# A change to a kernel

A Trainium2 kernel in raw Bass. Each change is traced through the code before it is run; then its result is given, and at the end why.

## The inputs

From the reference program:

~~~python
D_MODEL = 1024
BATCH = 1
SEQ = 512
DEPTH = 2
DEC_BATCH = 1
DEC_SEQ = 32
PAST_LEN = 1024
CHUNK = 64
POOL_WINDOWS = (2, 4, 8, 16)
POOL_GROUPS = len(POOL_WINDOWS)
POOL_WIDTH = D_MODEL // 2
POOL_GD = POOL_WIDTH // POOL_GROUPS
POOL_BUF = max(POOL_WINDOWS) - 1
RET_HEADS = 4
RET_DK = D_MODEL // 8
RET_DV = D_MODEL // 8
RET_WIDTH = RET_HEADS * RET_DV
N_BRANCH = 2
IN_WIDTH = POOL_WIDTH + 4 * RET_WIDTH + N_BRANCH * D_MODEL
D_FF = ((8 * D_MODEL // 3 + 127) // 128) * 128
N_MOD = 9
ROPE_BASE = 10000.0
EPS = 1e-6
kernel_name = "hybrid_pool_retention_streaming_step"
F32 = jnp.float32
_drawn_inputs = setup_inputs
def setup_inputs(seed: int = 0) -> dict:
    key = jax.random.key(seed)
    ks = jax.random.split(key, 24)
    D = D_MODEL
    def nrm(k, shape, s):
        return jax.random.normal(k, shape, jnp.float32) * s
    return {
        "x_prompt": nrm(ks[0], (BATCH, SEQ, D), 1.0),
        "x_sample": nrm(ks[1], (DEC_BATCH, DEC_SEQ, D), 1.0),
        "c_prompt": nrm(ks[2], (BATCH, D), 1.0),
        "c_sample": nrm(ks[3], (DEC_BATCH, D), 1.0),
        "cache_pool": nrm(ks[4], (DEPTH, DEC_BATCH, POOL_BUF, POOL_WIDTH), 1.0),
        "state_ret": nrm(ks[5], (DEPTH, DEC_BATCH, RET_HEADS, RET_DK, RET_DV), 0.3),
        "w_ada": nrm(ks[6], (DEPTH, D, N_MOD * D), 0.5 * D ** -0.5),
        "b_ada": nrm(ks[7], (DEPTH, N_MOD * D), 0.01),
        "norm_g": 1.0 + nrm(ks[8], (DEPTH, 3, D), 0.1),
        "w_up1": nrm(ks[9], (DEPTH, D, 2 * D_FF), D ** -0.5),
        "w_down1": nrm(ks[10], (DEPTH, D_FF, D), D_FF ** -0.5),
        "w_up2": nrm(ks[11], (DEPTH, D, 2 * D_FF), D ** -0.5),
        "w_down2": nrm(ks[12], (DEPTH, D_FF, D), D_FF ** -0.5),
        "w_in": nrm(ks[13], (DEPTH, D, IN_WIDTH), D ** -0.5),
        "pool_map": nrm(ks[14], (DEPTH, POOL_GROUPS, POOL_GD, POOL_GD), POOL_GD ** -0.5),
        "pool_scale": 1.0 + nrm(ks[15], (DEPTH, POOL_WIDTH), 0.1),
        "w_pool_out": nrm(ks[16], (DEPTH, POOL_WIDTH, D), POOL_WIDTH ** -0.5),
        "ret_gn": 1.0 + nrm(ks[17], (DEPTH, RET_WIDTH), 0.1),
        "w_ret_out": nrm(ks[18], (DEPTH, RET_WIDTH, D), RET_WIDTH ** -0.5),
        "w_o": nrm(ks[19], (DEPTH, D, D), D ** -0.5),
        "final_g": 1.0 + nrm(ks[20], (D,), 0.1),
    }
def setup_inputs(seed=0):
    import zlib
    import numpy as np
    out = dict(_drawn_inputs(seed))
    spreads = {}
    factors = {'ret_gn': 3.525}
    for name, (base, spread) in spreads.items():
        noise = np.random.default_rng([zlib.crc32(name.encode()), seed]).standard_normal(out[name].shape)
        drawn = base * np.exp(spread * noise) if base else spread * noise
        out[name] = __import__('jax').numpy.asarray(drawn.astype(out[name].dtype))
    for name, factor in factors.items():
        out[name] = (out[name] * factor).astype(out[name].dtype)
    return out
~~~

## The kernel

This version passes the check below. Parts that the changes do not touch are left out, as marked.

~~~python
from contextlib import ExitStack
import numpy as np
import concourse.bass as bass
from concourse import mybir
ALU = mybir.AluOpType
ACT = mybir.ActivationFunctionType
F32 = mybir.dt.float32
F32R = mybir.dt.float32r
P = 128
D = 1024
TP, TS = 512, 32
T = TP + TS
HT = T // 2
KD = D // P
DEPTH = 2
FF = 2816
HK = FF // P // 2
HEADS, DK = 4, 128
GROUPS, HALO = 4, 15
# ... lines 20 to 26 left out
CHUNKS = 6
# ... lines 28 to 32 left out
R_B, R_N, R_PS, R_GN, R_FG, R_ALL = 0, 72, 96, 100, 104, 112
R_CACHE = HALO * GROUPS
K_ID, K_ONE, K_EPS, K_COS, K_SIN = 0, 128, 256, 258, 258 + T
# ... lines 36 to 38 left out
K_ZETAS = K_ZETA + HEADS * JB
K_GBLK = K_ZETAS + HEADS
K_INV = K_GBLK + HEADS
# ... lines 42 to 47 stand in the diff
       ("head", 2), ("w", 1), ("norm", 1), ("split", 2), ("win", 3), ("g", 0), ("mean", 2), ("map", 0),
       ("var", 2), ("w", 0), ("head", 3), ("w", 1), ("gate", 0), ("norm", 2), ("split", 3), ("g", 1), ("ret", 0),
       ("mean", 3), ("w", 0), ("map", 1), ("var", 3), ("w", 1), ("norm", 3), ("gate", 1), ("ret", 1))
SLOTS = {}
for step_ in MID:
# ... lines 53 to 63 stand in the diff
    def __init__(self, start=0):
        self.n = start
# ... lines 66 to 71 left out
def trunk_kernel(nc, x_prompt, x_sample, c_prompt, c_sample, cache_pool, state_ret, w_ada, b_ada,
# ... lines 73 to 76 left out
    with ctx:
        def sb(name, shape, dt=F32, stack=ctx):
            return stack.enter_context(nc.sbuf_tensor(name, [P, *shape], dt))
        def sem(name):
            return ctx.enter_context(nc.semaphore(name))
# ... lines 82 to 88 left out
        vec_t = sb("vec_t", [DEPTH * R_ALL])
        cache_t = sb("cache_t", [DEPTH * R_CACHE])
        c_silu = sb("c_silu", [2 * KD])
        c_by = sb("c_by", [KD, 2])
# ... lines 93 to 100 left out
        with ExitStack() as st:
            rows_in = sb("rows_in", [DEPTH, 2, P], stack=st)
# ... lines 103 to 108 stand in the diff
            ada_acc = [sb(f"ada_acc{n}", [2, 512], stack=st) for n in range(2)]
        with ExitStack() as st:
            q = sb("q", [HEADS, T], stack=st)
            with ExitStack() as st2:
                k = sb("k", [HEADS, T], stack=st2)
                v = sb("v", [TOK, HEADS * DK], stack=st2)
                yp_hi, yp_lo = sb("yp_hi", [GROUPS, T], F32R, st2), sb("yp_lo", [GROUPS, T], F32R, st2)
                with ExitStack() as st3:
                    masked = sb("masked", [2, TP], stack=st3)
                    kz = sb("kz", [TOK, DK], stack=st3)
                    pf = sb("pf", [2, PW], stack=st3)
                    win = [sb(f"win{n}", [PW], stack=st3) for n in range(2)]
                    first = sb("first", [16], stack=st3)
                    gn_hi, gn_lo = sb("gn_hi", [T], F32R, st3), sb("gn_lo", [T], F32R, st3)
                    masked_s = sb("masked_s", [TS], stack=st3)
                    q_xi = sb("q_xi", [TS], stack=st3)
                    pool_rows = sb("pool_rows", [2, 512], stack=st3)
                m_hi, m_lo = sb("m_hi", [KD // 2, T], F32R, st2), sb("m_lo", [KD // 2, T], F32R, st2)
            ry_hi, ry_lo = sb("ry_hi", [HEADS, T], F32R, st), sb("ry_lo", [HEADS, T], F32R, st)
        acc = ctx.enter_context(nc.psum_tensor("acc", [P, 4, 512], F32))
        ps_mod = ctx.enter_context(nc.psum_tensor("ps_mod", [P, 512], F32))
        ps_misc = ctx.enter_context(nc.psum_tensor("ps_misc", [P, 512], F32))
        ps_sum = ctx.enter_context(nc.psum_tensor("ps_sum", [P, 2, 512], F32))
        ident = const[:, K_ID:K_ID + P]
# ... lines 133 to 136 left out
        rows_landed = sem("rows_landed")
        x_landed = sem("x_landed")
        raw_landed = [sem(f"raw_landed{p}") for p in range(2)]
# ... lines 140 to 146 stand in the diff
        c_ready = sem("c_ready")
        ones_ok = sem("ones_ok")
# ... lines 149 to 151 left out
        rows_copied = sem("rows_copied")
        c_ok = sem("c_ok")
        row_copied = sem("row_copied")
# ... lines 155 to 191 left out
            return prod[:, n % 2, :, :].rearrange("p a t -> p (a t)")
        def map_tile(g):
# ... lines 194 to 199 stand in the diff
            for r0, r1, t in ((R_B, R_N, b_ada[layer:layer + 1, :].rearrange("a (k f) -> (a k) f", f=P)),
                              (R_N, R_PS, norm_g[layer, :, :].rearrange("a (k f) -> (a k) f", f=P)),
                              (R_PS, R_GN, pool_scale[layer:layer + 1, :].rearrange("a (k f) -> (a k) f", f=P)),
                              (R_GN, R_FG, ret_gn[layer:layer + 1, :].rearrange("a (k f) -> (a k) f", f=P)),
                              (R_FG, R_ALL, final_g.rearrange("(k f) -> k f", f=P))):
                eng.dma_start(rows_in[r0:r1, layer, 0, :], t).then_inc(landed, 16)
            eng.dma_start(rows_in[0:R_CACHE, layer, 1, :],
                          cache_pool[layer, 0].rearrange("t (g f) -> (t g) f", f=P)).then_inc(landed, 16)
        block = ctx.enter_context(nc.Block())
        def tallies(count):
            return [Tally() for _ in range(count)]
        @block.sync
# ... lines 212 to 220 stand in the diff
                for dst, src in (first_part, second_part):
                    sp.dma_start(dst, src).then_inc(raw_landed[p], 16)
# ... lines 223 to 236 left out
            def ffn(layer, w_up, w_down, begun=0):
                for half in range(2):
                    for n in range(HK):
                        if half or n >= begun:
                            up((half + n) % 2, w_up, layer, half * HK + n)
# ... lines 242 to 255 stand in the diff
                sp.dma_start(s_old[:, :, :], state_ret.rearrange("l a h p n -> p l (a h) n")[:, layer])\
                    .then_inc(s_landed, 16)
                for kind, n in MID:
                    slot = SLOTS.get((kind, n))
# ... lines 260 to 286 left out
            for layer in range(DEPTH):
                layer_loads(layer)
            for t in range(TOK):
                sp.wait_ge(out_copied, t + 1)
                if t < JB:
                    sp.dma_start(y_prompt[0, t * P:(t + 1) * P, :], y_out[:, t % 2, :]).then_inc(out_done[t % 2], 16)
                else:
                    sp.dma_start(y_sample[0], y_out[0:TS, t % 2, :]).then_inc(out_done[t % 2], 16)
            sp.wait_ge(out_done[0], 16 * 3)
            sp.wait_ge(out_done[1], 16 * 2)
        @block.gpsimd
        def _(pool):
# ... lines 299 to 311 left out
            def turn(first=False, last=False):
                for n in range(KD if first else KD - 1):
                    square_part(n)
                if not first:
# ... lines 316 to 318 left out
                if not first:
# ... lines 320 to 337 left out
            def bring(layer, stage):
                for l, c in moved(layer, stage):
                    for kp in range(4):
                        slot = ada.n % RING
                        pool.wait_ge(ada_used, ada.at(1 - RING))
                        pool.dma_start(ada_raw[slot][:, :, :], ada_source(l, c, kp)).then_inc(ada_landed[slot], 16)
# ... lines 344 to 354 left out
        def _(pe):
# ... lines 356 to 358 left out
            mm = pe.matmul
# ... lines 360 to 367 left out
            def product(out, ws, xs, nk, ready=None):
                for kk in range(nk):
                    if ready is not None and kk in (0, nk - 1):
                        pe.wait_ge(u_ready, ready + (2 * kk if kk else 2 * nk - 4))
                    for n, (a, b) in enumerate(((0, 0), (0, 1), (1, 0))):
                        last = mm(out, ws(a, kk), xs(b, kk), start=(kk == 0 and n == 0),
# ... lines 374 to 381 left out
            def unit_half(p, hf, bank, follow=False, second=False):
                w = w_view(p, "p (b k n) -> p b k n", SLOT, b=2, k=KD)
                take(bank)
                if follow:
                    for kk in range(KD):
# ... lines 387 to 390 left out
                        for b in range(2):
                            for n, (c, d) in enumerate(((0, 0), (0, 1), (1, 0))):
                                last = mm(acc[:, 2 * bank + b, 0:HT], w[c][:, b, kk, :],
# ... lines 394 to 403 left out
            def block_unit(p, place=None):
                begin_unit()
                w = w_view(p, "p (b k n) -> p b k n", SLOT, b=2, k=KD)
                for hf in range(2):
# ... lines 408 to 412 left out
                    if place is not None:
                        mods(place[0], place[1] + hf)
            def mods(todo, place):
                n, behind = divmod(place - LATE - 3, 4)
                if behind or not 0 <= n < len(todo):
                    return
                ada.step(4)
                pe.wait_ge(ada_used, ada.at())
                c = todo[n][1]
                for g in range(2):
                    for b in range(4):
                        last = mm(mod_cols(c // CHUNKS, (c % CHUNKS) * 4 + b, 1)[:, 0, g:g + 1],
# ... lines 425 to 443 stand in the diff
                                     ident[0:2, 0:2], is_transpose=True, start=True, stop=True)
                last.then_inc(rows_turned, 1)
                ada.step(DIRECT)
            def column_sum(kk, *hfs):
                pe.wait_ge(sq_split, squares.at(1))
                squares.step()
                for hf in hfs:
                    for b, part in enumerate((h_hi, h_lo)):
                        last = mm(ps_sum[:, hf, 0:HT], ones[:, :], part[:, kk, cols(hf)],
                                  start=(kk == 0 and b == 0), stop=(kk == KD - 1 and b == 1))
# ... lines 454 to 459 stand in the diff
                take(p)
                for b in range(JB):
                    pe.matmul(acc[:, 2 * p, b * P:(b + 1) * P], x_in[:, b, kk * P:(kk + 1) * P], ident,
# ... lines 463 to 492 stand in the diff
                    u_first = u_t.at(1)
                    u_t.step(2 * HK)
                    for n in range(KD):
                        begin_unit()
                        w = w_view((half + 1 + n) % 2, "p (k n) -> p k n", HK * P, k=HK)
                        take(n % 2)
                        for hf in range(2):
                            last = product(acc[:, 2 * (n % 2) + hf, 0:HT], lambda a, kk: w[a][:, kk, :],
                                           parts(u_hi, u_lo, hf), HK,
# ... lines 502 to 508 left out
                        mods(todo, place + n)
            def head(hd):
# ... lines 511 to 513 left out
                for b in range(JB):
                    pe.matmul(acc[:, 0, b * P:(b + 1) * P], k[:, hd, b * P:(b + 1) * P], ident,
                              is_transpose=True, start=True, stop=True)
                done(0, pe.matmul(acc[0:TS, 1, 0:P], k[:, hd, TP:T], ident, is_transpose=True, start=True, stop=True))
                bank = (ps_mod, ps_misc)
# ... lines 519 to 521 left out
                def values(b):
                    mask_t.step()
                    pe.wait_ge(masked_ok, mask_t.at())
                    pe.matmul(ps_sum[:, 0, b * P:TP], v[:, b, own], masked[:, b % 2, 0:TP - b * P],
# ... lines 526 to 540 left out
                pe.matmul(ps_sum[0:TS, 1, 0:TS], k[:, hd, TP:T], q[:, hd, TP:T], start=True, stop=True)\
# ... lines 542 to 545 left out
                pe.matmul(ps_sum[:, 1, 64:64 + TS], v[0:TS, JB, own], masked_s[0:TS, :], start=True, stop=False)
                pe.matmul(ps_sum[:, 1, 64:64 + TS], s_old[:, hd, :], q_xi[:, :], start=False, stop=True)\
# ... lines 548 to 563 left out
            def middle():
# ... lines 565 to 608 left out
                for mh in range(2):
# ... lines 610 to 623 left out
                    def outs(i):
                        for e in range(2):
                            begin_unit()
                            w = w_view(e, "p (k n) -> p k n", 4 * 256, k=4)
                            for b in range(2):
# ... lines 629 to 640 left out
                                for kk in range(4):
                                    if kk == 3:
                                        pe.wait_ge(side_ready, side_t.at())
                                    for hf in range(2):
                                        for n, (c, d) in enumerate(((0, 0), (0, 1), (1, 0))):
                                            last = mm(acc[:, 2 * b + hf, 0:HT], w[c][:, kk, b * P:(b + 1) * P],
                                                      (m_hi, m_lo)[d][:, kk, cols(hf)],
                                                      start=(kk == 0 and n == 0), stop=(kk == 3 and n == 2))
                                done(b, last)
# ... lines 650 to 660 stand in the diff
                ffn(moved(layer, 2))
            column_sum(KD - 1, 1)
            for t in range(TOK):
# ... lines 664 to 671 left out
                for kk in range(KD):
                    last = pe.matmul(acc[0:rows, 2 * p + kk // 4, (kk % 4) * P:(kk % 4 + 1) * P],
                                     x[:, kk, t * P:t * P + rows], ident, is_transpose=True, start=True, stop=True)
                done(p, last)
        @block.scalar
        def _(act):
# ... lines 678 to 685 left out
            act.dma_start(const[:, 0:K_COS], consts[:, 0:K_COS]).then_inc(ident_in, 16)
            act.dma_start(x_in[:, 0:JB, :], x_prompt[0].rearrange("(b p) f -> p b f", p=P)).then_inc(x_landed, 16)
# ... lines 688 to 697 stand in the diff
                act.activation(w_hi[p][:, :], raw[p][:, :], ACT.Copy).then_inc(w_rounded, 1)
                lands[p].step()
# ... lines 700 to 709 left out
            def norm_root(hf):
                norms.step()
                act.wait_ge(sums_ready, norms.at())
                act.activation(rstd[:, hf * HT:(hf + 1) * HT], ps_sum[:, hf, 0:HT], ACT.Sqrt, scale=1.0 / D, bias=eps)\
                    .then_inc(root_ok, 1)
            def round_h(s, q):
                kk, half = q % KD, q // KD
                to = scaled_x(q)
                scale_t.step()
                act.wait_ge(scaled, scale_t.at())
                for a, b, g in own_spans(half):
                    last = act.activation(h_hi[:, kk, a:b], to[:, a - half * HT:b - half * HT], ACT.Identity,
                                          bias=coef[:, s, 0, kk, g:g + 1], scale=1.0)
                if kk % 2:
                    for a, b, g in own_spans(half):
                        part = to[:, a - half * HT:b - half * HT]
                        last = act.activation(part, part, ACT.Identity, bias=coef[:, s, 0, kk, g:g + 1], scale=1.0)
                last.then_inc(h_rounded, 1)
# ... lines 728 to 730 left out
            def turn(s, first=False):
                if not first:
                    last_square(0)
# ... lines 734 to 765 stand in the diff
                    square(n, (acc_free[p], pairs[p].at(1)))
            def ffn(s, last_stage):
                def swish(p):
                    wait_group(p)
                    act.activation(acted[:, p, 0, :], acc[:, 2 * p, 0:HT], ACT.Silu).then_inc(acted_ok, 1)
                for half in range(2):
                    for n in range(HK):
                        if half == 0 and n == 0:
                            for q in range(KD, 2 * KD):
                                round_h(s, q)
# ... lines 776 to 779 left out
                            split(0)
# ... lines 781 to 784 left out
                        if n:
                            split((half + n + 1) % 2)
                        for hf in range(2):
                            swish(hf)
                    split(half)
                    for n in range(KD - half):
# ... lines 791 to 793 left out
                        if not (half == 1 and last_stage and n >= KD - 2):
                            split((half + 1 + n) % 2)
            def middle():
                def head(hd):
                    wait_group(0)
                    for b in range(JB):
                        act.activation(kz[:, b, :], acc[:, 0, b * P:(b + 1) * P], ACT.Copy,
                                       scale=const[:, K_ZETA + hd * JB + b:K_ZETA + hd * JB + b + 1])
                    act.activation(kz[0:TS, JB, :], acc[0:TS, 1, 0:P], ACT.Copy,
# ... lines 803 to 805 left out
                    act.activation(q[:, hd, 0:TP], ps_sum[:, 0, :], ACT.Copy)
                    act.activation(q[:, hd, TP:T], ps_sum[:, 1, 64:64 + TS], ACT.Copy).then_inc(y_copied, 1)
# ... lines 808 to 813 left out
                for kind, n in MID:
                    if kind == "w":
                        split(n)
                    if kind in ("split", "mean"):
                        gn_t.step()
                    if kind == "qk":
                        if n >= 2:
                            act.wait_ge(gn_split, gn_t.at())
                        for hf in range(2):
                            wait_group(hf)
                            z = tmp[:, hf, :].rearrange("p (a t) -> p a t", a=2)
                            act.activation(z[64:128], acc[0:64, 2 * hf:2 * hf + 2, 0:HT], ACT.Copy)
                            act.activation(z[0:64], acc[64:128, 2 * hf:2 * hf + 2, 0:HT], ACT.Copy)\
                                .then_inc(swapped, 1)
                    elif kind == "v":
                        for t in range(TOK):
                            p, rows = (n * TOK + t) % 2, (P if t < JB else TS)
                            wait_group(p)
                            act.activation(v[0:rows, t, n * 256:(n + 1) * 256], acc[0:rows, 2 * p, 0:256], ACT.Copy)\
                                .then_inc(acc_free[p], 1)
                    elif kind == "pool":
# ... lines 835 to 846 left out
                        for s in range(2):
                            last = act.activation(pool_rows[0:HALO, s, n * 256:(n + 1) * 256],
                                                  ps_misc[0:HALO, s * 256:(s + 1) * 256], ACT.Copy)
# ... lines 850 to 855 left out
                    elif kind == "map":
                        for e in range(2):
                            wait_group(e)
                            act.activation(halves(map_tile(2 * n + e)), pair_banks(e), ACT.Copy,
                                           scale=vec_t[:, bass.ds(layer_of[0] * R_ALL + (R_PS + 2 * n + e), 1)])\
# ... lines 861 to 871 left out
                    elif kind == "g":
                        for hf in range(2):
# ... lines 874 to 877 left out
                            act.activation(acted[:, hf, :, :], pair_banks(hf), ACT.Silu).then_inc(acc_free[hf], 1)
                gated_t.step(2)
                act.wait_ge(gated, gated_t.at())
                for mh in range(2):
                    def gate_out(i):
# ... lines 883 to 886 left out
                        split(0)
                        for hf in range(2):
                            wait_group(hf)
                        split(1)
# ... lines 891 to 894 left out
                    def outs(i):
                        for e in range(2):
# ... lines 897 to 901 left out
                            split(e)
# ... lines 903 to 906 left out
            for layer in range(DEPTH):
# ... lines 908 to 912 left out
                if layer == 0:
                    act.wait_ge(const_in, 16)
# ... lines 915 to 920 stand in the diff
                act.wait_ge(tails_out, layer * 32 + 64)
            last_square(0)
# ... lines 923 to 925 left out
            for t in range(TOK):
# ... lines 927 to 930 left out
                act.activation(y_out[0:rows, p, :].rearrange("p (b n) -> p b n", b=2), acc[0:rows, 2 * p:2 * p + 2, :],
                               ACT.Copy).then_inc(out_copied, 1)
            act.wait_ge(tails_out, 32 * DEPTH + 32)
            for p in range(2):
                act.wait_ge(s_out[p], 64 * DEPTH + 32)
        @block.vector
        def _(dve):
            unit, ada, pair0, pair1, norms, h_t, odd_t, rounded_t, u_t, swap_t, tails, mask_t, sc_t, y_t, \
                gn_t, sq_t, sums_t, gated_t, steps, chunk = tallies(20)
# ... lines 940 to 955 left out
            def split(p):
                dve.wait_ge(w_rounded, unit.at(1))
                dve.tensor_tensor(w_lo[p][:, :], raw[p][:, :], f(w_hi[p][:, :]), ALU.subtract).then_inc(w_split, 1)
                unit.step()
            def ada_rows(todo, place):
                n, kp = divmod(place, 4)
                if n >= len(todo):
                    return
                slot, to = ada.n % RING, ada_acc[n % 2]
                dve.wait_ge(ada_landed[slot], 16 * (ada.n // RING + 1 - (DIRECT - slot + RING - 1) // RING))
                if kp == 0 and chunk.n >= 2:
                    dve.wait_ge(mods_summed, chunk.at(-1))
                if kp:
                    dve.wait_ge(ada_used, ada.n)
                for e in range(2):
                    for g in range(2):
                        by = c_by[:, 2 * kp + e, g:g + 1]
                        if kp == 0 and e == 0:
                            step(dve.tensor_scalar(to[:, g, :], ada_raw[slot][:, e, :], by, None, ALU.mult))
# ... lines 975 to 977 left out
                        last = dve.scalar_tensor_tensor(to[:, g, :], ada_raw[slot][:, e, :], by, to[:, g, :],
                                                        ALU.mult, ALU.add)
                        if e and g:
                            last.then_inc(ada_used, 1)
                        else:
                            step(last)
                ada.step()
                if kp == 3:
# ... lines 986 to 993 stand in the diff
                    step(dve.tensor_tensor(mod_s[:, j:j + n, g], mod_cols(s, j, n)[:, :, g],
                                           vec_t[:, layer * R_ALL + R_B + 24 * s + j:layer * R_ALL + R_B + 24 * s + j + n],
                                           ALU.add))
                settled()
            def shift_scale(s, layer):
                bias_of(s, layer, 0, 2 * KD)
                o = layer * R_ALL + R_N + KD * s
                step(dve.tensor_copy(coef[:, s, 0, :, :], mod_s[:, 0:KD, :]))
                for g in range(2):
                    step(dve.scalar_tensor_tensor(coef[:, s, 1, :, g], mod_s[:, KD:2 * KD, g], 1.0,
                                                  vec_t[:, o:o + KD], ALU.add, ALU.mult))
                settled()
            def gate_of(s, layer):
                bias_of(s, layer, 2 * KD, KD)
# ... lines 1008 to 1018 stand in the diff
                step(dve.reciprocal(rstd[:, cols(hf)], rstd[:, cols(hf)]))
                settled()
            def make_h(s, half, after=None):
                def scale(q):
                    for a, b, g in own_spans(half):
                        last = dve.scalar_tensor_tensor(scaled_x(q)[:, a - half * HT:b - half * HT], x[:, q % KD, a:b],
                                                        coef[:, s, 1, q % KD, g:g + 1], rstd[:, a:b],
                                                        ALU.mult, ALU.mult)
                    last.then_inc(scaled, 1)
                q0 = half * KD
                if half:
                    dve.wait_ge(h_ready[0], h_t.at())
                scale(q0)
                for q in range(q0, q0 + KD, 2):
                    if q >= 4:
                        dve.wait_ge(h_ready[1], odd_t.at(q // 2 - 1))
                    scale(q + 1)
                    if q + 2 < q0 + KD:
                        if q >= 2:
                            dve.wait_ge(h_ready[0], h_t.at())
                        scale(q + 2)
                    h_t.step()
                    rounded_t.step()
                    dve.wait_ge(h_rounded, rounded_t.at())
                    rounded_t.step()
                    kk = q % KD
                    for a, b, g in own_spans(half):
                        last = dve.scalar_tensor_tensor(h_lo[:, kk, a:b], scaled_x(q)[:, a - half * HT:b - half * HT],
                                                        coef[:, s, 0, kk, g:g + 1], f(h_hi[:, kk, a:b]),
                                                        ALU.add, ALU.subtract)
                    last.then_inc(h_ready[0], 1)
                    if after is not None:
                        after(q)
                if half:
                    odd_t.step(KD)
                    dve.wait_ge(h_ready[1], odd_t.at())
            def half_x(hf, s):
                dve.wait_ge(acc_ready[1], pair1.at(1))
                pair1.step()
                for h, a, b, c, g in PARTS:
                    if h == hf:
                        last = dve.scalar_tensor_tensor(x[:, KD - 1, c:c + b - a], acc[:, 2 + hf, a:b],
                                                        coef[:, s, 2, KD - 1, g:g + 1], x[:, KD - 1, c:c + b - a],
                                                        ALU.mult, ALU.add)
                last.then_inc(acc_free[1], 1)
            def split_second():
                dve.wait_ge(w_rounded, unit.at(1))
                n = SLOT // 2
                dve.tensor_tensor(w_lo[1][:, 0:n], raw[1][:, 0:n], f(w_hi[1][:, 0:n]), ALU.subtract)\
                    .then_inc(second_begun, 1)
                dve.tensor_tensor(w_lo[1][:, n:SLOT], raw[1][:, n:SLOT], f(w_hi[1][:, n:SLOT]), ALU.subtract)\
# ... lines 1070 to 1089 stand in the diff
                dve.wait_ge(acc_ready[p], pairs[p].at(1))
                pairs[p].step()
                for hf, a, b, c, g in PARTS:
                    last = dve.scalar_tensor_tensor(x[:, n, c:c + b - a], acc[:, 2 * p + hf, a:b],
                                                    coef[:, s, 2, n, g:g + 1], x[:, n, c:c + b - a],
                                                    ALU.mult, ALU.add)
# ... lines 1096 to 1110 stand in the diff
                    u_t.step()
                    dve.wait_ge(acted_ok, u_t.at())
# ... lines 1113 to 1116 left out
                    two_parts(u_hi[:, n, cols(hf)], u_lo[:, n, cols(hf)], prod[:, p, 0, :], u_ready)
                def early(q):
# ... lines 1119 to 1136 stand in the diff
                        if n:
                            split((half + n + 1) % 2)
                        for hf in range(2):
                            evict(n, hf, hf)
                            due(todo, place + 2 * n + hf)
                    place += 2 * HK
                    split(half)
                    for n in range(KD - half):
                        update_x(n, n % 2, s)
                        if not (half == 1 and last_stage and n >= KD - 2):
                            split((half + 1 + n) % 2)
                        due(todo, place + n)
                due(todo, place + KD - 1)
                while sets_due:
                    coefficients()
            def due(todo, place):
                if sets_due and place % 4 == 3:
                    coefficients()
                ada_rows(todo, place)
            def window_means(g, b):
# ... lines 1157 to 1160 left out
                step(dve.tensor_tensor(first[:, :], src[:, HALO:HALO + 16],
# ... lines 1162 to 1166 left out
                step(dve.tensor_tensor(other[:, 0:16], first[:, :], pf[:, b, HALO:HALO + 16], ALU.subtract))
                settled()
                two_parts(yp_hi[:, g, :], yp_lo[:, g, :], other[:, 0:T], yp_ready)
            def head(hd, layer):
                for b in range(JB):
# ... lines 1172 to 1174 left out
                    dve.tensor_tensor(masked[:, b % 2, 0:n], const[:, K_MASK + hd * TP:K_MASK + hd * TP + n],
                                      (ps_mod, ps_misc)[b % 2][:, 0:n], ALU.mult).then_inc(masked_ok, 1)
                sc_t.step()
                dve.wait_ge(sc_ready, sc_t.at())
                dve.tensor_tensor(masked_s[0:TS, :], const[0:TS, K_MASK + hd * TP:K_MASK + hd * TP + TS],
                                  ps_sum[0:TS, 1, 0:TS], ALU.mult).then_inc(masked_ok, 1)
# ... lines 1181 to 1189 left out
            def middle(layer):
                for kind, n in MID:
                    if kind == "w":
                        split(n)
# ... lines 1194 to 1232 left out
                    elif kind == "split":
# ... lines 1234 to 1255 left out
                    elif kind == "gate":
                        settled()
                        for hf in range(2):
                            freed(hf)
                            for b in range(2):
                                hd = 2 * n + b
                                last = dve.scalar_tensor_tensor(q[:, hd, cols(hf)], q[:, hd, cols(hf)],
                                                                vec_t[:, bass.ds(layer * R_ALL + (R_GN + hd), 1)],
# ... lines 1264 to 1270 left out
                for mh in range(2):
                    def gate_out(i):
                        for p in range(2):
                            pairs[p].step()
                        split(0)
# ... lines 1276 to 1284 left out
                        split(1)
                    for i in range(4):
                        gate_out(i)
                    def outs(i):
                        for e in range(2):
# ... lines 1290 to 1294 left out
                            split(e)
                    for i in range(2):
                        outs(i)
            for layer in range(DEPTH):
# ... lines 1299 to 1305 stand in the diff
                turn(2, 1)
                ffn(2, moved(layer, 2), layer == DEPTH - 1)
                tails.step()
            half_x(0, 2)
            reciprocal_root(0)
            half_x(1, 2)
            for half in range(2):
                if half:
                    reciprocal_root(1)
                for kk in range(KD):
                    dve.scalar_tensor_tensor(x[:, kk, cols(half)], x[:, kk, cols(half)], vec_t[:, R_FG + kk:R_FG + kk + 1],
# ... lines 1317 to 1320 left out
_OUTS = [((1, TP, D), "float32"), ((1, TS, D), "float32"), ((DEPTH, 1, HALO, 512), "float32"),
         ((DEPTH, 1, HEADS, DK, DK), "float32"), ((DEPTH, 1, HALO, 512), "float32"),
         ((DEPTH, 1, HEADS, DK, DK), "float32")]
# ... lines 1324 to 1346 left out
def kernel(**inputs):
# ... lines 1348 to 1351 left out
    for name in _INS:
        a = np.ascontiguousarray(inputs[name])
        arrays[f"in_{name}"] = a
        args.append(nc.dram_tensor(f"in_{name}", a.shape, mybir.dt.from_np(a.dtype), kind="ExternalInput").ap())
    arrays["in_consts"] = constants()
    args.append(nc.dram_tensor("in_consts", (P, K_ALL), F32, kind="ExternalInput").ap())
    for i, (shape, dtype) in enumerate(_OUTS):
        args.append(nc.dram_tensor(f"out_{i}", shape, mybir.dt.from_np(np.dtype(dtype)), kind="ExternalOutput").ap())
    trunk_kernel(nc, *args)
    r = run_bass_kernel_spmd(nc, [arrays], core_ids=[0])
    return tuple(r.results[0][f"out_{i}"] for i in range(len(_OUTS)))
~~~

## The check

Each version is built for the chip and then run in the instruction-level simulator with its race detector on. The run must end, and the outputs must be finite and agree with the reference within bounds. A version can fail by a data race, a semaphore race, a deadlock, NaN or inf, wrong values, a read of memory that it has not written, or a refusal by the build. The simulator fills memory that was never written with NaN and refuses most reads of bytes that still belong to an earlier tile. The race detector takes semaphore waits and drains, with what follows from them, as order. Queue order serves between TensorE's matmuls and transposes, except in the row-tile case below; on another engine it does not order a compute instruction's write after an earlier compute instruction's read, whatever the distance. It also counts as data races, when nothing orders them, two engines on one PSUM bank and 32-partition quadrant, reads included; two matmuls from different row tiles of one tiling mode into one bank and quadrant; and two Pool instructions in which different Q7 cores both read or both write the same 16 partitions, the cores being counted from each operand's start partition. A wait on an engine's compute instruction covers its earlier compute instructions. Most reads of SBUF or PSUM bytes last written under another tensor's name are refused, padding included.

## Change 1, to the kernel above

~~~diff
--- before.py
+++ after.py
@@ -42,6 +42,7 @@
 K_ALL = K_INV + GROUPS * 16
 RING = 3
 DIRECT = 16
+FIRST_RING = 5
 MID = (("pool", 0), ("w", 0), ("qk", 0), ("w", 1), ("win", 0), ("win", 1), ("v", 0), ("w", 0), ("qk", 1),
        ("head", 0), ("w", 1), ("split", 0), ("pool", 1), ("mean", 0), ("w", 0), ("qk", 2), ("var", 0), ("head", 1),
        ("w", 1), ("norm", 0), ("split", 1), ("win", 2), ("v", 1), ("mean", 1), ("w", 0), ("qk", 3), ("var", 1),
@@ -53,11 +54,8 @@
     if step_[0] in ("qk", "v", "pool", "map", "g"):
         SLOTS[step_] = len(SLOTS) % 2
 def moved(layer, stage):
-    first = {(0, 0): (0, 4), (0, 2): (1, 0), (1, 0): (1, CHUNKS)}.get((layer, stage))
-    if first is None:
-        return ()
-    last = CHUNKS if stage else 3 * CHUNKS
-    return tuple((first[0], c) for c in range(first[1], last))
+    first, last = ((4, 16), (16, 24), (24, 36), (36, 36))[2 * layer + stage // 2]
+    return tuple(divmod(c, 3 * CHUNKS) for c in range(first, last))
 PLACES = 4 * HK + 2 * KD
 LATE = 3
 class Tally:
@@ -103,6 +101,8 @@
             x_in = sb("x_in", [TOK, D], stack=st)
             y_out = sb("y_out", [2, D], stack=st)
             mod_row = sb("mod_row", [4, 512], stack=st)
+            c_rows = sb("c_rows", [P], stack=st)
+            more_raw = [sb(f"more_raw{n}", [2, 512], stack=st) for n in range(FIRST_RING - RING)]
         with ExitStack() as st:
             u_hi, u_lo = sb("u_hi", [HK, T], F32R, st), sb("u_lo", [HK, T], F32R, st)
             ada_raw = [sb(f"ada_raw{n}", [2, 512], stack=st) for n in range(RING)]
@@ -140,7 +140,9 @@
         w_rounded = sem("w_rounded")
         w_split = sem("w_split")
         second_begun = sem("second_begun")
-        ada_first = [sem(f"ada_first{n}") for n in range(RING)]
+        ada_first = [sem(f"ada_first{n}") for n in range(FIRST_RING)]
+        c_landed = sem("c_landed")
+        c_turned = sem("c_turned")
         ada_landed = [sem(f"ada_landed{n}") for n in range(RING)]
         ada_used = sem("ada_used")
         mods_summed = sem("mods_summed")
@@ -194,6 +196,9 @@
             return prod[:, g % 2, :, :].rearrange("p a t -> p (a t)")
         def mod_cols(s, j=0, n=24):
             return ps_mod[:, 48 * s + 2 * j:48 * s + 2 * (j + n)].rearrange("p (j g) -> p j g", g=2)
+        first_raw = ada_raw + more_raw
+        def first_bank(c):
+            return (ps_misc[:, :], ps_sum[:, 0, :], ps_misc[:, :], ps_mod[:, :])[c]
         def ada_source(layer, c, kp):
             return w_ada.rearrange("l (k p) n -> p l k n", p=P)[:, layer, 2 * kp:2 * kp + 2, c * 512:(c + 1) * 512]
         def load_vectors(eng, layer, landed):
@@ -212,9 +217,7 @@
         def _(sp):
             unit, = tallies(1)
             for n, t in enumerate((c_prompt, c_sample)):
-                sp.dma_start(rows_in[R_CACHE + n * KD:R_CACHE + (n + 1) * KD, 0, 1, :],
-                             t.rearrange("a (k f) -> (a k) f", f=P)).then_inc(rows_landed, 16)
-            load_vectors(sp, 0, rows_landed)
+                sp.dma_start(c_rows[n * KD:(n + 1) * KD, :], t.rearrange("a (k f) -> (a k) f", f=P)).then_inc(c_landed, 16)
             def load(p, first_part, second_part):
                 if unit.n >= 2:
                     sp.wait_ge(w_split, unit.at(-1))
@@ -242,14 +245,17 @@
                     for n in range(KD):
                         rows((half + 1 + n) % 2, w_down, layer, half * HK, HK, n * P, P)
             def direct(n):
-                if n >= RING:
-                    sp.wait_ge(ada_used, n - RING + 1)
-                sp.dma_start(ada_raw[n % RING][:, :, :], ada_source(0, n // 4, n % 4)).then_inc(ada_first[n % RING], 16)
+                if n >= FIRST_RING:
+                    sp.wait_ge(ada_used, n - FIRST_RING + 1)
+                sp.dma_start(first_raw[n % FIRST_RING][:, :, :], ada_source(0, n // 4, n % 4))\
+                    .then_inc(ada_first[n % FIRST_RING], 16)
             def layer_loads(layer):
                 if layer == 0:
                     for n in range(DIRECT):
                         direct(n)
-                        if n == RING - 1:
+                        if n == FIRST_RING - 1:
+                            load_vectors(sp, 0, rows_landed)
+                        if n == 12:
                             for j in range(2):
                                 up(j, w_up1, 0, j)
                 ffn(layer, w_up1, w_down1, 0 if layer else 2)
@@ -425,19 +431,19 @@
                                   ada_acc[n % 2][:, g, b * P:(b + 1) * P], const[:, K_ONE:K_ONE + 1],
                                   start=True, stop=True)
                 last.then_inc(mods_summed, 1)
-            def direct_rows():
-                pe.wait_ge(c_ready, 1)
-                for c in range(DIRECT // 4):
-                    if c >= 2:
-                        pe.wait_ge(row_copied, c - 1)
-                    for kp in range(4):
-                        n = 4 * c + kp
-                        pe.wait_ge(ada_first[n % RING], 16 * (n // RING + 1))
-                        for e in range(2):
-                            last = mm((ps_misc, ps_mod)[c % 2][0:2, :], c_by[:, 2 * kp + e, :],
-                                      ada_raw[n % RING][:, e, :], start=(kp == 0 and e == 0),
-                                      stop=(kp == 3 and e == 1))
-                        last.then_inc(ada_used, 1)
+            def direct_rows(c):
+                if c == 0:
+                    pe.wait_ge(c_ready, 1)
+                if c == 2:
+                    pe.wait_ge(row_copied, 1)
+                for kp in range(4):
+                    n = 4 * c + kp
+                    pe.wait_ge(ada_first[n % FIRST_RING], 16 * (n // FIRST_RING + 1))
+                    for e in range(2):
+                        last = mm(first_bank(c)[0:2, :], c_by[:, 2 * kp + e, :], first_raw[n % FIRST_RING][:, e, :],
+                                  start=(kp == 0 and e == 0), stop=(kp == 3 and e == 1))
+                    last.then_inc(ada_used, 1)
+            def turn_rows():
                 pe.wait_ge(row_copied, DIRECT // 4)
                 for j in range(DIRECT):
                     last = pe.matmul(mod_cols(0, j, 1)[:, 0, :], mod_row[0:2, j // 4, (j % 4) * P:(j % 4 + 1) * P],
@@ -454,6 +460,10 @@
                     if kk == KD - 1:
                         last.then_inc(sums_ready, 1)
             pe.wait_ge(ident_in, 16)
+            pe.wait_ge(c_landed, 16 * 2)
+            pe.matmul(ps_mod[:, 0:2 * KD], c_rows[0:2 * KD, :], ident[0:2 * KD, 0:2 * KD], is_transpose=True,
+                      start=True, stop=True).then_inc(c_turned, 1)
+            direct_rows(0)
             pe.wait_ge(x_landed, 16 * 2)
             for kk in range(KD):
                 p = kk % 2
@@ -463,30 +473,28 @@
                               is_transpose=True, start=True, stop=True)
                 done(p, pe.matmul(acc[:, 2 * p + 1, 0:TS], x_in[0:TS, JB, kk * P:(kk + 1) * P], ident[0:TS, 0:TS],
                                   is_transpose=True, start=True, stop=True))
-            pe.wait_ge(rows_landed, 16 * (2 + 6 * DEPTH))
+            pe.wait_ge(rows_landed, 16 * 6 * DEPTH)
             for layer in range(DEPTH):
-                pe.matmul(ps_misc[:, layer * 192:layer * 192 + R_ALL], rows_in[0:R_ALL, layer, 0, :],
+                pe.matmul(ps_sum[:, 1, layer * 192:layer * 192 + R_ALL], rows_in[0:R_ALL, layer, 0, :],
                           ident[0:R_ALL, 0:R_ALL], is_transpose=True, start=True, stop=True)
-                n = R_CACHE + (2 * KD if layer == 0 else 0)
-                last = pe.matmul(ps_misc[:, layer * 192 + R_ALL:layer * 192 + R_ALL + n], rows_in[0:n, layer, 1, :],
+                n = R_CACHE
+                last = pe.matmul(ps_sum[:, 1, layer * 192 + R_ALL:layer * 192 + R_ALL + n], rows_in[0:n, layer, 1, :],
                                  ident[0:n, 0:n], is_transpose=True, start=True, stop=True)
             last.then_inc(rows_t, 1)
+            direct_rows(1)
+            direct_rows(2)
             def ffn(todo):
                 for half in range(2):
-                    place = half * (2 * HK + KD)
+                    place = half * (2 * HK + KD) - 4
                     for n in range(HK):
                         if half == 0 and n == 0:
                             begin_unit()
                             unit_half(0, 0, 0, follow=True)
-                            mods(todo, place)
                             pe.wait_ge(second_begun, seconds.at(1))
                             seconds.step()
                             unit_half(1, 0, 1, second=True)
-                            mods(todo, place + 1)
                             unit_half(0, 1, 0, follow=True)
-                            mods(todo, place + 2)
                             unit_half(1, 1, 1)
-                            mods(todo, place + 3)
                         elif half or n > 1:
                             block_unit((half + n) % 2, (todo, place + 2 * n))
                     place += 2 * HK
@@ -650,11 +658,14 @@
                     for i in range(2):
                         outs(i)
             pe.wait_ge(ones_ok, 1)
+            pe.wait_ge(rows_copied, 2 * DEPTH)
+            pe.wait_ge(row_copied, 2)
             for kk in range(KD):
                 column_sum(kk, 0, 1)
             for layer in range(DEPTH):
                 if layer == 0:
-                    direct_rows()
+                    direct_rows(3)
+                    turn_rows()
                 ffn(moved(layer, 0))
                 layers_begun[0] = 1
                 middle()
@@ -688,10 +699,10 @@
             act.dma_start(x_in[0:TS, JB, :], x_sample[0]).then_inc(x_landed, 16)
             load_vectors(act, 1, rows_landed)
             layer_of = [0]
-            def copy_rows():
-                for c in range(DIRECT // 4):
-                    act.wait_ge(ada_used, 4 * (c + 1))
-                    act.activation(mod_row[0:2, c, :], (ps_misc, ps_mod)[c % 2][0:2, :], ACT.Copy).then_inc(row_copied, 1)
+            def copy_row(c):
+                act.wait_ge(ada_used, 4 * (c + 1))
+                act.activation(mod_row[0:2, c, :], first_bank(c)[0:2, :], ACT.Copy).then_inc(row_copied, 1)
+            def rest_of_const():
                 act.dma_start(const[:, K_COS:K_ALL], consts[:, K_COS:K_ALL]).then_inc(const_in, 16)
             def split(p):
                 act.wait_ge(raw_landed[p], lands[p].at(1) * 32)
@@ -734,32 +745,35 @@
                 norm_root(0)
                 if first:
                     norm_root(1)
-                    copy_rows()
+                    split(0)
+                    split(1)
+                    copy_row(3)
+                    rest_of_const()
                 for q in (0, 1):
                     round_h(s, q)
-                if first:
-                    split(0)
-                else:
+                if not first:
                     last_square(1)
-                for q in (2, 3, 4, 5):
+                for q in (2, 3, 4, 5, 6, 7):
                     round_h(s, q)
-                split(1)
-                for q in (6, 7):
-                    round_h(s, q)
+                    if q == 5 and s != 1 and not first:
+                        split(1)
                 if not first:
                     norm_root(1)
+            act.wait_ge(c_turned, 1)
+            act.activation(c_silu[:, :], ps_mod[:, 0:2 * KD], ACT.Silu).then_inc(c_ok, 1)
+            copy_row(0)
             for kk in range(KD):
                 pairs[kk % 2].step()
                 square(kk, (acc_free[kk % 2], pairs[kk % 2].at(1)))
             act.wait_ge(rows_t, 1)
             for layer in range(DEPTH):
                 o = layer * 192
-                act.activation(vec_t[:, layer * R_ALL:(layer + 1) * R_ALL], ps_misc[:, o:o + R_ALL], ACT.Copy)\
+                act.activation(vec_t[:, layer * R_ALL:(layer + 1) * R_ALL], ps_sum[:, 1, o:o + R_ALL], ACT.Copy)\
                     .then_inc(rows_copied, 1)
                 act.activation(cache_t[:, layer * R_CACHE:(layer + 1) * R_CACHE],
-                               ps_misc[:, o + R_ALL:o + R_ALL + R_CACHE], ACT.Copy).then_inc(rows_copied, 1)
-            act.activation(c_silu[:, :], ps_misc[:, R_ALL + R_CACHE:R_ALL + R_CACHE + 2 * KD], ACT.Silu)\
-                .then_inc(c_ok, 1)
+                               ps_sum[:, 1, o + R_ALL:o + R_ALL + R_CACHE], ACT.Copy).then_inc(rows_copied, 1)
+            copy_row(1)
+            copy_row(2)
             def down_steps(n, p, last_half):
                 wait_group(p)
                 if last_half:
@@ -915,6 +929,8 @@
                 turn(1)
                 for n in range(KD, 2 * KD):
                     round_h(1, n)
+                    if n == KD + 3:
+                        split(1)
                 middle()
                 turn(2)
                 ffn(2, layer == DEPTH - 1)
@@ -986,8 +1002,8 @@
                     chunk.step()
                     filled(*todo[n])
             def filled(layer, c):
-                if c % CHUNKS == CHUNKS - 1:
-                    sets_due.append((layer, c // CHUNKS, chunk.n))
+                if c % CHUNKS in (3, 5):
+                    sets_due.append((layer, c // CHUNKS, c % CHUNKS, chunk.n))
             sets_due = []
             def bias_of(s, layer, j, n):
                 for g in range(2):
@@ -1008,11 +1024,12 @@
                 step(dve.tensor_scalar(coef[:, s, 2, :, :], mod_s[:, 2 * KD:, :], 0.5, None, ALU.mult))
                 settled()
             def coefficients():
-                layer, s, chunks = sets_due.pop(0)
+                layer, s, c, chunks = sets_due.pop(0)
                 dve.wait_ge(mods_summed, chunks)
-                if (layer, s) != (0, 0):
+                if c == 3:
                     shift_scale(s, layer)
-                gate_of(s, layer)
+                else:
+                    gate_of(s, layer)
             def reciprocal_root(hf):
                 norms.step()
                 dve.wait_ge(root_ok, norms.at())
@@ -1070,20 +1087,21 @@
                     .then_inc(w_split, 1)
                 unit.step()
             def turn(s, before=None):
-                def first_split(q):
-                    if before is None and q == 2:
-                        split(0)
+                def second_half(q):
+                    if before is not None and q == 0:
+                        half_x(1, before)
                 if before is not None:
                     half_x(0, before)
                 reciprocal_root(0)
                 if before is None:
                     reciprocal_root(1)
+                    split(0)
+                    split_second()
                     dve.wait_ge(rows_turned, 1)
                     shift_scale(0, 0)
-                else:
-                    half_x(1, before)
-                make_h(s, 0, first_split)
-                split_second()
+                make_h(s, 0, second_half)
+                if s != 1 and before is not None:
+                    split_second()
                 if before is not None:
                     reciprocal_root(1)
             def update_x(n, p, s):
@@ -1096,15 +1114,15 @@
                 last.then_inc(acc_free[p], 1)
             dve.wait_ge(ident_in, 16)
             dve.tensor_copy(ones[:, :], const[:, K_ONE:K_ONE + P]).then_inc(ones_ok, 1)
+            dve.wait_ge(c_ok, 1)
+            dve.tensor_copy(c_by[:, :, :], c_silu[:, :].rearrange("p (g k) -> p k g", g=2)).then_inc(c_ready, 1)
+            dve.wait_ge(c_ready, 1)
             for kk in range(KD):
                 p = kk % 2
                 dve.wait_ge(acc_ready[p], pairs[p].at(1))
                 pairs[p].step()
                 dve.tensor_copy(x[:, kk, 0:TP], acc[:, 2 * p, :])
                 dve.tensor_copy(x[:, kk, TP:T], acc[:, 2 * p + 1, 0:TS]).then_inc(acc_free[p], 1)
-            dve.wait_ge(c_ok, 1)
-            dve.tensor_copy(c_by[:, :, :], c_silu[:, :].rearrange("p (g k) -> p k g", g=2)).then_inc(c_ready, 1)
-            dve.wait_ge(c_ready, 1)
             ada.step(DIRECT)
             def ffn(s, todo, last_stage):
                 def evict(n, hf, p):
@@ -1119,18 +1137,14 @@
                     if q == KD + 2:
                         evict(0, 0, 0)
                 for half in range(2):
-                    place = half * (2 * HK + KD)
+                    place = half * (2 * HK + KD) - 4
                     for n in range(HK):
                         if half == 0 and n == 0:
                             make_h(s, 1, early)
                             evict(1, 0, 1)
-                            due(todo, place)
-                            due(todo, place + 1)
                             evict(0, 1, 0)
-                            due(todo, place + 2)
                             split(0)
                             evict(1, 1, 1)
-                            due(todo, place + 3)
                             continue
                         if half == 0 and n == 1:
                             continue
@@ -1299,7 +1313,7 @@
                 turn(0, None if layer == 0 else 2)
                 ffn(0, moved(layer, 0), False)
                 turn(1, 0)
-                make_h(1, 1)
+                make_h(1, 1, lambda q: split_second() if q == KD + 4 else None)
                 if layer == 0:
                     dve.wait_ge(const_in, 16)
                 middle(layer)
~~~

### Trace

1. Hunks in order.
- `FIRST_RING = 5`; `moved` now cuts the 36 chunks into (4,16), (16,24), (24,36), (36,36).
- SBUF: `c_rows` and two `more_raw` join the `x_in` scope.
- Semaphores: five `ada_first`, plus `c_landed`, `c_turned`.
- `first_raw`, `first_bank`: chunks 0 to 3 go to ps_misc, ps_sum 0, ps_misc, ps_mod.
- SP: c goes to `c_rows`; `load_vectors` follows direct(4); the first two `up` loads follow direct(12).
- PE: `direct_rows(c)`, `turn_rows`, c transposed into ps_mod, rows transposed into ps_sum bank 1, places shifted by -4, two waits before the column sums.
- ACT: `copy_row`, reordered `turn`, `split(1)` moved into the round_h(1, n) loop.
- DVE: sets split into shift/scale (c 3) and gate (c 5); `turn` reordered; c_by earlier; `due` shifted; split_second inside make_h(1,1).

2. Space and overlay. The first scope is rows_in 2048 + x_in 20480 + y_out 8192 + mod_row 8192 + c_rows 512 + more_raw 8192 = 47616 bytes. The next scope starts at the same base with u_hi and u_lo, 2*11*544*4 = 47872, and then ada_raw. Does more_raw collide with ada_raw? 47616 < 47872, so in that scope it overlays u_lo only. That closes, by 256 bytes.

3. First writers of c_rows. Two DMAs fill rows 0:8 and 8:16, and PE waits `c_landed` 32, the full total. The transpose reads [0:16] with ident[0:16,0:16] into ps_mod columns 0:16. ACT waits `c_turned`, writes c_silu and increments c_ok; DVE makes c_by and increments c_ready. Row order is g*8+k, matching "(g k)". Does a later ps_mod write race ACT's read? direct_rows(3) comes after c_ready, which follows c_ok. Ordered.

4. Direct ring. Item n goes to slot n%5, and SP waits ada_used n-4. Item 5 waits 1 (item 0 read), item 10 waits 6, item 15 waits 11. PE waits ada_first[n%5] at 16*(n//5+1); a slot's next DMA is issued only after its earlier item was consumed, so no wait can be met by mixed increments.

5. Handover to the Pool DMAs, which use ada_raw modulo 3 with `ada.at(1 - RING)`. Item 16 goes to slot 1, last direct user 11 (needs 12), and waits 14. Item 17, slot 2, last user 12 (needs 13), waits 15. Item 18, slot 0, last user 15 (needs 16), waits 16. All covered. DVE's own ada_used increments begin after `rows_turned`, so after all sixteen from PE.

6. Deadlock at the start. PE direct_rows(0) needs items 0 to 3, which SP issues freely, and c_ready, which DVE now makes before its x copies. ACT does c_silu and copy_row(0) before the squares. rows_landed: 6 DMAs by SP after item 4 plus 6 by ACT make 192 = 16*6*2. Items 5 to 7 need ada_used 1 to 3. direct_rows(1) needs 4 to 7; direct_rows(2) needs 8 to 11, the last of which waits ada_used 7. direct(12) waits 8; `up` for j 0 and 1 skips the `unit.n >= 2` wait. Items 13 to 15 wait 9 to 11, reached by direct_rows(2). No cycle.

7. PSUM banks. ps_misc: chunk 2 waits row_copied 1, so copy_row(0) is done. ps_sum 0 holds chunk 1, and column_sum waits row_copied 2. ps_sum 1 holds the rows, up to column 192+112+60 = 364, and column_sum waits rows_copied 4. ACT reads bank 1 while PE fills bank 0: different banks, which the Trainium skill's PSUM page permits. turn_rows waits row_copied 4 before overwriting ps_mod. The new rows_copied wait puts ACT's eight squares before the column sums; the printed square call is handed acc_free counts supplied by the x copies. The rest of `square` is left out.

8. First turn. ACT runs norm_root(0), norm_root(1), split(0), split(1), copy_row(3). DVE runs both reciprocals, split(0), split_second, then waits rows_turned, which needs copy_row(3). The raws were loaded before item 13. One split per unit on each engine, in the same order.

9. Places. DVE starts `due` at n=2 with -4+4 = 0; half 0 updates are 18 to 25, half 1 is 26 to 47, then 48 to 54, then 55. PE matches: blocks 0 to 17, products 18 to 25, and so on. Twelve chunks need places 0 to 47. mods for chunk n sit at place 4n+6, the last at 50. Does a set wait for mods that PE cannot reach? Chunk n fills at DVE place 4n+3 and its set runs at 4n+7, after PE's 4n+6. For the first gate (n=1): filled at 7, mods at 10, coefficients at 11, before update_x at 18. Last (n=11): 47, 50, 51. No cycle.

10. Does PE write ps_mod while DVE reads a set? coefficients() runs ahead of ada_rows at the same place, and PE's next mods needs the ada_used increment that ada_rows gives. Ordered. Middle's `head` reuses ps_mod; are sums lost across it? The first todo ends at chunk 15, completing set (0,2) shift, and its set runs at place 51. Chunks 16, 17 come in layer 0's last ffn, with its gate ready at place 11. Nothing straddles.

11. coef reuse. Layer 1's set 0 is written in layer 0's ffn(2), after turn(1,0) used its gate. Layer 1's set 2 is written in ffn(0) of layer 1, after half_x(1, 2) inside turn(0, 2).

12. Deferred half_x(1): DVE runs it after q=0, having waited for roundings 0 and 1. ACT does round 0, 1 and then last_square(1), so it can be fed. make_h's first half reads only first-half columns of x. The Pool lines of turn are left out, but DVE's first wait on the odd parts is at q=4, after half_x.

13. Moved second split. For s=1, ACT splits at round KD+3; DVE follows at q=KD+4 once 12 and 13 are rounded. split precedes round 12, so there is no cycle. w_hi[1] was last read by down product 7, whose completion precedes last_square(1). For s 0 and 2, ACT's split after q=5 also follows last_square(1). MID's ("w",0) comes next, so slot order holds.

14. Weighing: the riskiest new access is the Pool refill of ada_raw after a ring of five, closed by `pool.wait_ge(ada_used, ada.at(1 - RING))` reaching 16 for slot 0. No printed line yields a fault; what remains is the left-out Pool and square code. The forecast is a pass.

Verdict before the run: it passes the check (chance of passing: 82 in 100).

### Result

The version passed the check. It also gave the right result on a Trainium2 chip.

## Why change 1 passed

A near version deadlocked:

~~~text
DeadlockException: Deadlock detected!
simulate(): machine quiescent with 22 timeline(s) still parked — deadlock:
  core 0 I-1301: parked on SemWait { wait: SyncWait { sync_type: semaphore, id: 121, ant_name: Some("c_ready"), wait_mode: sem_ge_imm, wait_value: Some(1), wait_reg: None }, receive_overhead_ns: 12 }
  core 0 I-21051: parked on SemWait { wait: SyncWait { sync_type: semaphore, id: 125, ant_name: Some("acc_free0"), wait_mode: sem_ge_imm, wait_value: Some(2), wait_reg: None }, receive_overhead_ns: 8 }
[cut]
~~~

From that version to this one:

~~~diff
--- before.py
+++ after.py
@@ -760,4 +760,7 @@
                 if not first:
                     norm_root(1)
+            act.wait_ge(c_turned, 1)
+            act.activation(c_silu[:, :], ps_mod[:, 0:2 * KD], ACT.Silu).then_inc(c_ok, 1)
+            copy_row(0)
             for kk in range(KD):
                 pairs[kk % 2].step()
@@ -1086,5 +1089,5 @@
             def turn(s, before=None):
                 def second_half(q):
-                    if before is not None and q == 2:
+                    if before is not None and q == 0:
                         half_x(1, before)
                 if before is not None:
~~~

The easiest place to break was the new start-up chain. PE now runs `direct_rows(0)`, with `pe.wait_ge(c_ready, 1)`, before it transposes x. DVE waits `c_ok` before its x copies.

The lines that keep it right stand before ACT's square loop: `act.wait_ge(c_turned, 1)`, the Silu with `.then_inc(c_ok, 1)`, and `copy_row(0)`. c is transposed after `ident_in` and `c_landed` alone, so nothing in that chain needs x.

The near version lacked these three lines, and no other printed line increments `c_ok`. DVE then stops at `c_ok` and never increments `c_ready`. The instruction parked on `c_ready` is therefore PE's in `direct_rows(0)`, since DVE's own `c_ready` wait comes after `c_ok`. The one parked on `acc_free0` at 2 is likely ACT's first square, which is handed `pairs[0].at(1)`; without PE's transposes DVE cannot free that bank. The rule is in the code: a wait needs an increment that can be reached.

The other differing line, `q == 0` for `q == 2`, likely prevents a second cycle, not run. ACT rounds 0 and 1 and then calls `last_square(1)`, which likely needs `half_x(1, before)`. At q = 2 DVE would first wait for a rounding that ACT has not reached.

The trace in hindsight. Step 6 decided it, with step 3: `c_ok` and `c_ready` are produced before the squares and x copies. Step 12 covered the other line that differs.

Step 12 is false in "having waited for roundings 0 and 1": `rounded_t` steps once before the wait and once after it, so at q = 0 DVE waits for one rounding more than before, rounding 0 only. Step 13 is false likewise in "once 12 and 13 are rounded": the wait at q = KD+4 covers rounding 12, not 13. Neither changes the order: ACT does rounding 0 before `last_square(1)`, and its `split(1)` precedes rounding 12.

Step 5 rested on Pool's left-out start count, steps 7 and 12 on the left-out `square` and `last_square`. The run and the chip result found no fault there.

To carry over. When a start-up producer is moved ahead of work that used to precede it, check that each new wait (`c_ok`, `c_ready`) has an increment reachable before any engine blocks on that work, and repeat the check where a deferred call feeds another engine between its roundings.
